# A change to a kernel

A Trainium2 kernel in raw Bass. Each change is traced through the code before it is run; then its result is given, and at the end why.

## The inputs

From the reference program:

~~~python
D_MODEL = 2048
BATCH = 1
SEQ = 256
DEPTH = 1
MIX_WIDTH = D_MODEL
DIFF_WIDTH = MIX_WIDTH // 2
MLA_WIDTH = MIX_WIDTH - DIFF_WIDTH
DIFF_HEAD_DIM = 64
DIFF_V_DIM = 2 * DIFF_HEAD_DIM
DIFF_HEADS = DIFF_WIDTH // DIFF_V_DIM
DIFF_ROT_DIM = DIFF_HEAD_DIM // 4
ROPE_THETA = 500000.0
LAMBDA_INIT_STD = 0.1
MLA_V_DIM = 128
MLA_HEADS = MLA_WIDTH // MLA_V_DIM
MLA_NOPE_DIM = 128
MLA_ROPE_DIM = 64
MLA_ROPE_THETA = 10000.0
Q_LORA_RANK = D_MODEL // 4
KV_LORA_RANK = D_MODEL // 8
D_FF = 4 * D_MODEL
Q_BLOCK = 128
NORM_EPS = 1e-6
N_MOD = 6
DIFF_Q_COLS = DIFF_HEADS * 2 * DIFF_HEAD_DIM
DIFF_K_COLS = DIFF_HEADS * 2 * DIFF_HEAD_DIM
DIFF_V_COLS = DIFF_HEADS * DIFF_V_DIM
IN_COLS = DIFF_Q_COLS + DIFF_K_COLS + DIFF_V_COLS + Q_LORA_RANK + KV_LORA_RANK + MLA_ROPE_DIM
HEAD_DIM = 128
MOBA_HEADS = 8
MOBA_BLOCK = 256
MOBA_TOPK = 3
DSA_HEADS = 8
IDX_HEADS = 16
IDX_DIM = 64
DSA_TOPK_MAX = 256
D_FF_2 = 4 * D_MODEL
ROPE_THETA_2 = 10000.0
Q_CHUNK = 32
RMS_EPS = 1e-6
def setup_inputs(seed=0):
    out = dict(first_inputs(seed))
    for name, value in second_inputs(seed + 1).items():
        if name != "x":
            out[name + "_2"] = value
    return out
def setup_inputs(seed=0):
    import zlib
    import numpy as np
    out = dict(_drawn_inputs(seed))
    spreads = {}
    factors = {'g_norm_mix': 5.476,
     'lambda_q1': 3.966,
     'lambda_k1': 5.527,
     'lambda_q2': 8.0,
     'lambda_k2': 8.0,
     'g_diff_sub': 4.765,
     'g_q_a': 8.0,
     'g_kv_a': 6.742,
     'g_norm_ffn': 2.827,
     'g_pre_mix_2': 2.905,
     'g_post_mix_2': 16.339,
     'g_pre_ffn_2': 49.662,
     'g_post_ffn_2': 89.151}
    for name, (base, spread) in spreads.items():
        noise = np.random.default_rng([zlib.crc32(name.encode()), seed]).standard_normal(out[name].shape)
        drawn = base * np.exp(spread * noise) if base else spread * noise
        out[name] = __import__('jax').numpy.asarray(drawn.astype(out[name].dtype))
    for name, factor in factors.items():
        out[name] = (out[name] * factor).astype(out[name].dtype)
    return out
~~~

## The kernel

This version passes the check below. Parts that the changes do not touch are left out, as marked.

~~~python
from contextlib import ExitStack
import numpy as np
import concourse.bass as bass
from concourse import mybir
ALU = mybir.AluOpType
ACT = mybir.ActivationFunctionType
AX = mybir.AxisListType
F32 = mybir.dt.float32
F32R = mybir.dt.float32r
I32 = mybir.dt.int32
P = 128
D = 2048
S = 256
QT = S // P
KT = D // P
EPS = 1e-6
HEADS = 8
# ... lines 18 to 58 left out
def constants():
# ... lines 60 to 81 left out
    parts = [("ident", np.eye(P)), ("ones", np.ones((P, P))), ("turn64", turn(64, 32)),
# ... lines 83 to 88 left out
    at, n = {}, 0
    for name, m in parts:
        at[name] = (n, n + m.shape[1])
        n += m.shape[1]
    return np.ascontiguousarray(np.concatenate([m for _, m in parts], 1).astype(np.float32)), at
# ... lines 94 to 103 left out
NORMS = [("mix", 16), ("qlat", 4), ("kvlat", 2), ("ffn", 16), ("final", 16), ("premix", 16), ("post", 16),
         ("preffn", 16), ("postffn", 16)]
SPLIT_NORMS = ("mix", "qlat", "kvlat", "ffn", "premix", "preffn")
def build(nc, A, out, at):
# ... lines 108 to 117 left out
    with ctx:
        def sb(name, shape, dt=F32):
            return ctx.enter_context(nc.sbuf_tensor(name, shape, dt))
        def sem(name):
            return ctx.enter_context(nc.semaphore(name))
        xT = sb("xT", [P, KT, S])
# ... lines 124 to 128 left out
        ada_ring = [sb(f"ada_ring{i}", [P, D // ADA]) for i in range(ADA)]
        cross = sb("cross", [P, 4, S])
        consts = sb("consts_sb", [P, at["inv_d"][1]])
# ... lines 132 to 138 left out
        tables = sb("tables", [P, 4, S])
        wi = sb("wi", [P, QT, IDX_HEADS])
        top8 = sb("top8", [P, QT, 8])
        work = sb("work", [P, 7, 4 * S])
        with nc.sbuf_tensor("proj", [P, 56, S], F32) as proj:
# ... lines 144 to 146 left out
        ps = ctx.enter_context(nc.psum_tensor("ps", [P, 8, 512], F32))
        def const(name):
            a, b = at[name]
            return consts[:, a:b]
        ident, ones = const("ident"), const("ones")
        index_relued = [work[:, t, :].rearrange("p (j n) -> p j n", n=S) for t in range(QT)]
        scores = [work[:, 3 + t, :].rearrange("p (j n) -> p j n", n=S) for t in range(QT)]
        pT = work[:, 5:7, :].rearrange("p t (j n) -> p t j n", n=S)
        ada_acc = lambda a: work[:, 2 * a:2 * a + 2, :].rearrange("p a n -> p (a n)")
        rstd = work[:, 6, 0:S]
        rstd2 = work[:, 6, S:2 * S]
        root_tmp = work[:, 6, 2 * S:3 * S]
        silu_wide = work[:, 2, 0:32 * KT].rearrange("p (k n) -> p k n", n=32)
        mod_rows = work[:, 2, NC:2 * NC]
        block_rows = [work[:, 3, 0:NC], mod_rows]
        diff_pT = work[:, 5, :].rearrange("p (k j n) -> p k j n", k=QT, j=2)
        pair_tiles = [[ada_ring[0][:, :], ada_ring[1][:, :]], [work[:, 0, :], work[:, 1, :]],
                      [proj[:, 36 + 4 * u:40 + 4 * u, :].rearrange("p t n -> p (t n)") for u in range(2)]]
        tok = lambda k: work[:, 6, QT * k:QT * k + QT]
        diagonal = work[:, 6, 2 * S:3 * S].rearrange("p (t n) -> p t n", t=QT)
        pair_wide = work[:, 2, 0:32 * KT].rearrange("p (k n) -> p k n", n=32)
        stat_rows = work[:, 6, S:2 * S]
        head_root, head_mean, head_tmp = (work[:, 6, k * HEADS * QT:(k + 1) * HEADS * QT] for k in range(3))
        vec_rows = work[:, 5, 0:512].rearrange("p (k n) -> p k n", n=P)
        lam_rows = work[:, 5, 512:768]
        lam_work = work[:, 5, 768:1024]
        pos_i = cross[0:1, 0, :].bitcast(I32)
        pos_f = cross[0:1, 1, :]
        pos = work[:, 4, 0:S]
        ang = [work[:, 4, (1 + k) * S:(2 + k) * S] for k in range(3)]
        norm_tmp, kv_norm_tmp = proj[:, 32:48, :], proj[:, 30:32, :]
        block_tmp = proj[:, 48:56, :]
        sq_sum, sq_piece = proj[:, 48:52, :], [proj[:, 52:56, :], cross]
        stat_piece = [sq_sum, cross[:, :, :], sq_piece[0], sq_sum]
        stat_cols = ps[:, 4, S:S + 2 * QT]
        start_ring = [[proj[:, 16 + 8 * k + 4 * t:20 + 8 * k + 4 * t, :].rearrange("p t n -> p (t n)") for t in range(2)] for k in range(4)]
        start_ring += pair_tiles[0:2]
        DQ, DK, DV, QL, KL, KPE, VM, QN, QR, KN = 0, 8, 16, 24, 28, 52, 24, 32, 40, 44
        MQ, MK, MV, SQ, SK, SV, QI = 0, 8, 16, 24, 32, 40, 48
        GATE = (48, 52, 8, 12, 16, 20, 32, 36)
# ... lines 187 to 192 stand in the diff
        ada_landed = [sem(f"ada_landed{i}") for i in range(ADA)]
        hi_ready, lo_ready, weights_used = sem("hi_ready"), sem("lo_ready"), sem("weights_used")
        group_out = sem("group_out")
        squared, ff_hi, gate_exp, gate_plus, gated = (sem(n) for n in ("squared", "ff_hi", "gate_exp", "gate_plus", "gated"))
        relued = sem("relued")
        ada_used, acc_cleared, seg_reduced, mod_ready = (sem(n) for n in ("ada_used", "acc_cleared", "seg_reduced", "mod_ready"))
        wide_ready, rows_summed, rows_copied = sem("wide_ready"), sem("rows_summed"), sem("rows_copied")
        SUMMED = {seg: k + 1 for k, seg in enumerate((4, 5, 6, 7, 8, 9, 10, 11))}
        SUM_BANK = {4: 5, 5: 4, 6: 5, 7: 6, 8: 6, 9: 4, 10: 6, 11: 4}
        TURN_BANK = {4: 7, 5: 7, 6: 4, 7: 5, 8: 7, 9: 4, 10: 7, 11: 7}
        SUM_ROWS = {4: proj[:, 8:10, :], 8: proj[:, 48:50, :], 9: work[:, 0, 0:NC], 10: work[:, 0, 0:NC], 11: work[:, 2, 0:NC]}
# ... lines 204 to 207 left out
        scale_landed = [sem(f"scale_landed{i}") for i in range(6)]
        pair_landed = [sem(f"pair_landed{i}") for i in range(PAIRS)]
        vecs_turned, vecs_ready, silu_exp = (sem(n) for n in ("vecs_turned", "vecs_ready", "silu_exp"))
        lam_exp_in, lam_exp, lam_row, lam_spread, lam_ready = (sem(n) for n in ("lam_exp_in", "lam_exp", "lam_row", "lam_spread", "lam_ready"))
        pos_ready, pos_spread, pos_copied, pool_step, angle_ready, sin_ready = (
            sem(n) for n in ("pos_ready", "pos_spread", "pos_copied", "pool_step", "angle_ready", "sin_ready"))
        x_turned, x_ready = sem("x_turned"), sem("x_ready")
        dve_link = sem("dve_link")
        sq_ready, sq_added, sum_spread, normed, n_hi, acts_ready = (
            sem(n) for n in ("sq_ready", "sq_added", "sum_spread", "normed", "n_hi", "acts_ready"))
        mean_ready, root_taken = sem("mean_ready"), sem("root_taken")
        rows_block, turned_block, mods_block = sem("rows_block"), sem("turned_block"), sem("mods_block")
        y_cleared = sem("y_cleared")
        stat_copied = sem("stat_copied")
        stat_ready, stat_read, rs_diagonal, rs_spread = (sem(n) for n in ("stat_ready", "stat_read", "rs_diagonal", "rs_spread"))
        x_updated = sem("x_updated")
        shift_step, shift_roped = sem("shift_step"), sem("shift_roped")
        turned, rope_step, roped, scored, masked, row_max, neg_max, exp_done, inv_sum, second_scaled, probs_ready = (
            sem(n) for n in ("turned", "rope_step", "roped", "scored", "masked", "row_max", "neg_max", "exp_done",
                             "inv_sum", "second_scaled", "probs_ready"))
        p_turned, pT_ready, pv_done, o_stored = (sem(n) for n in ("p_turned", "pT_ready", "pv_done", "o_stored"))
        dn_sq, dn_sum, dn_diagonal, dn_spread, dn_normed, dn_hi = (
            sem(n) for n in ("dn_sq", "dn_sum", "dn_diagonal", "dn_spread", "dn_normed", "dn_hi"))
# ... lines 231 to 237 stand in the diff
        block_chunks = [(c, g) for c in range(FULL // BLOCKS) for g in range(OPEN)]
        pair_after = {(PER_BLOCK + 3 + 27 * p // 9 if p < KT - MOVED else 44 + 18 * (p - KT + MOVED) // 15): p for p in range(2 * KT - MOVED)}
        PAIRS_AHEAD = sum(n < SUM_AT for n in pair_after)
        BLOCK_ROWS = 2 * BLOCKS
        TILES = 2 * KT // BLOCKS
        tiles_after = {1: (0,), 2: (1, 2), 3: (3,), 4: (4, 5), 5: (6,), 6: (7, 8), 7: (9, 10), 8: (11, 12), 9: (13, 14, 15)}
        half_lo = (16, 18, 19, 21, 22, 24, 29, 30, 32, 33, 34, 35)
        half_sum = [proj[:, 16 + 4 * u:20 + 4 * u, :].rearrange("p t n -> p (t n)") for u in range(ADA)]
        half_tiles = [proj[:, a:a + 4, :].rearrange("p t n -> p (t n)") for a in (24, 28, 32, 48)]
        half_landed = [sem(f"half_landed{i}") for i in range(RING)]
        half_used = sem("half_used")
# ... lines 249 to 278 left out
        for name, tiles in NORMS:
# ... lines 280 to 282 left out
        for name, tiles in NORMS:
# ... lines 284 to 292 left out
        norm_tiles = dict(NORMS)
        split0, count = {}, 0
        for name, tiles in NORMS:
# ... lines 296 to 299 left out
        stat_at = {name: k for k, name in enumerate(("ffn", "final", "post", "preffn", "postffn"))}
        stat0 = {name: 4 * k for name, k in stat_at.items()}
        norm_at = {name: i for i, (name, _) in enumerate(NORMS)}
        block = ctx.enter_context(nc.Block())
        @block.sync
        def _(sp):
            def load(dst, src):
                sp.dma_start(dst, src).then_inc(consts_landed, 16)
# ... lines 308 to 318 left out
            sp.dma_start(xtok(), A["x"][0].rearrange("(t p) d -> p t d", p=P)).then_inc(x_landed, 16)
            def block_tile(b, m):
                col = (m // 8 == 0) * D + b * 2 * NC
                n = TILES * b + m
                if n >= START:
                    sp.wait_ge(ada_used, ADA * (n - START + 1))
                for t in range(2):
                    row = (2 * (m % 8) + t) * P
                    sp.dma_start(start_ring[n % START][t], w_ada[0][row:row + P, col:col + 2 * NC]).then_inc(start_landed[n % START], 16)
            def chunk(n, d, *parts):
                if n >= RAW:
                    sp.wait_ge(lo_ready, n - RAW + 1 + d)
                for dst, src in parts:
                    sp.dma_start(dst, src).then_inc(raw_landed[n % RAW], 16)
# ... lines 333 to 336 left out
            def ada_half(h):
                k, u, half = h // ADA, h % ADA, D // ADA
                if h == RING - 1:
                    sp.wait_ge(acts_ready, split_done["mix"])
                elif h < RING:
                    sp.wait_ge(ada_used, ADA * 2 * KT)
                else:
                    sp.wait_ge(half_used, h - RING + 1)
                sp.dma_start(half_tiles[h % RING], w_ada[0][k * P:(k + 1) * P, 2 * D + u * half:2 * D + (u + 1) * half])\
                    .then_inc(half_landed[h % RING], 16)
            def ada_pair(p):
                if p < PAIRS - 1:
                    sp.wait_ge(ada_used, ADA * 2 * KT)
                else:
                    last = p - PAIRS + 1
                    sp.wait_ge(ada_used, ADA * (2 * KT + last + (MOVED if last > PAIRS_AHEAD else 0)))
                seg, k, half = 2 + (p + MOVED) // KT, (p + MOVED) % KT, D // ADA
                for u in range(2):
                    sp.dma_start(pair_tiles[p % PAIRS][u], w_ada[0][k * P:(k + 1) * P, seg * D + u * half:seg * D + (u + 1) * half])\
                        .then_inc(pair_landed[p % PAIRS], 16)
            def scale_half(m):
                k, u, half = m // 2, m % 2, D // ADA
                if m < 2:
                    sp.wait_ge(ada_used, ADA * 4 * KT)
                elif m < 4:
                    sp.wait_ge(scored, 8)
                elif m < 6:
                    sp.wait_ge(pv_done, 4)
                else:
                    sp.wait_ge(ada_used, ADA * 4 * KT + m - 5)
                sp.dma_start(scale_tiles[m % 6], w_ada[0][k * P:(k + 1) * P, 4 * D + u * half:4 * D + (u + 1) * half])\
# ... lines 368 to 375 left out
            def loop(phase, w, col, pairs, per=FULL):
                n0 = first[phase][0]
                with sp.Fori(0, pairs) as i:
# ... lines 379 to 423 left out
            def feed_forward(phase, w1, w2):
                n0 = first[phase][0]
                with sp.Fori(0, QUARTERS) as q:
                    with sp.Fori(0, 2) as i:
                        groups(n0, q * (8 * FULL) + i * (2 * FULL), w1, q * D + i * (2 * NC), FULL)
                    with sp.Fori(0, 2) as i:
# ... lines 430 to 436 left out
                n = first["ki2"][0] + c
                rows = w[:, CK * c:CK * c + CK, 14 * NC:14 * NC + 80]
                chunk(n, 0, (slot(n, 144)[:, :, IDX_DIM:144], rows), (slot(n, 144)[:, :, 0:IDX_DIM], rows[:, :, 0:IDX_DIM]))
            loop("qk2b", w, 6 * NC, 2)
            groups(first["v2b"][0], 0, w, 10 * NC, FULL)
            loop("gates", w, 14 * NC + 80, 4)
            loop("moba", tiled["w_moba_out_2"], 0, 2, HALF)
            loop("dsa", tiled["w_dsa_out_2"], 0, 2, HALF)
# ... lines 445 to 451 stand in the diff
        N_CONSTS = 16 * (1 + sum(len(r) for r in VEC_ROWS) + 4 + 1)
        @block.gpsimd
        def _(pool):
            step = [0]
            def segment(n0, w, seg):
                half = D // ADA
                def tile(k, d):
                    for u in range(ADA):
                        pool.wait_ge(ada_used, ADA * (k - 1) + u + 1 + d * ADA)
                        rows = slice(0, P) if isinstance(d, int) else bass.ds(d * P + (k - n0) * P, P)
                        pool.dma_start(ada_ring[u][:, :], w[rows, seg * D + u * half:seg * D + (u + 1) * half])\
# ... lines 463 to 466 left out
            def link(ins):
                step[0] += 1
                ins.then_inc(pool_step, 1)
                pool.wait_ge(pool_step, step[0])
# ... lines 471 to 478 left out
            for k, inv in enumerate(("inv_m", "inv_d")):
                link(nc.gpsimd.tensor_scalar(ang[0], pos, const(inv), None, ALU.mult))
                for s, lead in enumerate((0.25, 0.0)):
                    a = tables[:, 2 * k + s, :]
                    link(nc.gpsimd.tensor_scalar(ang[1], ang[0], 1 / TWO_PI, lead, ALU.mult, ALU.add))
                    link(nc.gpsimd.tensor_scalar(ang[1], ang[1], MAGIC, None, ALU.add))
                    link(nc.gpsimd.tensor_scalar(ang[1], ang[1], -MAGIC, None, ALU.add))
                    src = ang[0]
                    for c in (c1, c2, c3):
                        link(nc.gpsimd.tensor_scalar(ang[2], ang[1], -c, None, ALU.mult))
                        link(nc.gpsimd.tensor_tensor(a, src, ang[2], ALU.add))
                        src = a
                    link(nc.gpsimd.tensor_scalar(a, a, lead * TWO_PI, EDGE, ALU.add, ALU.min))
# ... lines 492 to 495 left out
            for s in range(5, 2 * N_MOD):
# ... lines 497 to 502 left out
                if s == 11:
                    pool.wait_ge(x_updated, 8)
# ... lines 505 to 509 left out
        def _(act):
            def split_chunk(n, d=0):
# ... lines 512 to 516 left out
                nc.scalar.activation(hi[n % SPLIT][:, :], raw[n % RAW][:, :], ACT.Copy).then_inc(hi_ready, 1)
            def group(n, g, per=FULL, d=0, dg=0, kind="plain", up=0, dup=0, tile=None, batches={}, after={}):
# ... lines 519 to 524 left out
                if kind == "up":
                    act.wait_ge(acts_ready, split_done["ffn" if up < 4 * QUARTERS else "preffn"])
                    act.wait_ge(squared, up + 1 + dup)
                    nc.scalar.activation(f_acts[:, tile, 0:S], cross[:, :, :], ACT.Copy).then_inc(ff_hi, 1)
# ... lines 529 to 554 left out
            def copy_stats(name):
                act.wait_ge(stat_read, stat0[name] + 4)
                nc.scalar.activation(stat_rows, ps[:, 4, 0:S], ACT.Copy).then_inc(stat_copied, 1)
            def warm_root():
                nc.scalar.activation(work[:, 6, 1000:1002], ones[:, 0:2], ACT.Sqrt)
# ... lines 560 to 569 left out
            def root(dst, mean):
                roots[0] += 1
                act.wait_ge(mean_ready, roots[0])
# ... lines 573 to 575 left out
            def norm_split(name, tile0=0, shift=None, tmp=norm_tmp):
                for q, (a, b) in enumerate(pieces_of(name)):
                    act.wait_ge(normed, split0[name] + q + 1)
                    if shift is None:
                        nc.scalar.activation(acts[:, tile0 + a:tile0 + b, 0:S], tmp[:, a:b, :], ACT.Copy).then_inc(n_hi, 1)
# ... lines 581 to 590 left out
            for t in range(QT):
                for q in range(4):
                    act.wait_ge(x_turned, 4 * t + q + 1)
                    nc.scalar.activation(xT[:, 4 * q:4 * q + 4, t * P:(t + 1) * P],
                                         ps[:, 4 * t + q, :].rearrange("p (j n) -> p j n", n=P), ACT.Copy).then_inc(x_ready, 1)
            act.wait_ge(x_ready, 4 * QT)
            for q in range(4):
                square("mix", q, xT)
            norm_root()
            def copy_rows(seg):
                act.wait_ge(ada_used, ADA * KT * (seg + 1))
                act.wait_ge(turned_block, BLOCK_ROWS) if seg == 2 else act.wait_ge(seg_reduced, seg - 2)
                nc.scalar.activation(mod_rows, ps[:, 6, :], ACT.Copy).then_inc(rows_copied, 1)
            def copy_block(i):
# ... lines 605 to 607 left out
                nc.scalar.activation(block_rows[i % 2], ps[:, 6 + i % 2, :], ACT.Copy).then_inc(rows_block, 1)
# ... lines 609 to 634 left out
            nc.scalar.activation(tables[:, :, :], tables[:, :, :], ACT.Sin).then_inc(sin_ready, 1)
# ... lines 636 to 643 left out
            def diff_pT_copy(i, t):
                act.wait_ge(p_turned, 2 * i + t + 1)
                nc.scalar.activation(diff_pT[:, :, :, t * P:(t + 1) * P],
                                     ps[:, (7, 4)[t], :].rearrange("p (k j n) -> p k j n", k=QT, j=2), ACT.Copy).then_inc(pT_ready, 1)
# ... lines 648 to 659 left out
            def copy_sums(*segs):
                for seg in segs:
                    act.wait_ge(rows_summed, SUMMED[seg])
                    nc.scalar.activation(SUM_ROWS[seg], ps[:, SUM_BANK[seg], :], ACT.Copy).then_inc(rows_copied, 1)
# ... lines 664 to 668 left out
            group(n0 + FULL, g0 + 1, after=diff_step(1, {3: lambda: copy_rows(2)}))
# ... lines 670 to 674 left out
            def last_diff():
                diff_store(3)
                copy_rows(3)
            def head_squares():
                act.wait_ge(o_stored, 4)
                for h in range(2):
                    nc.scalar.activation(work[:, h, :], proj[:, DQ + 4 * h:DQ + 4 * h + 4, :], ACT.Square).then_inc(dn_sq, 1)
            def head_hi():
                for h in range(2):
                    act.wait_ge(dn_normed, h + 1)
                    nc.scalar.activation(acts[:, 4 * h:4 * h + 4, 0:S], work[:, 4 + h, :].rearrange("p (j n) -> p j n", n=S), ACT.Copy).then_inc(dn_hi, 1)
# ... lines 686 to 700 left out
            def mla_pT_copy(i, t):
                act.wait_ge(p_turned, MLA0 + 2 * i + t + 1)
                nc.scalar.activation(pT[:, :, :, t * P:(t + 1) * P], mla_banks(i, t).rearrange("p k (j n) -> p k j n", n=P), ACT.Copy)\
                    .then_inc(pT_ready, 1)
            def mla_hi(i):
                act.wait_ge(pv_done, KINDS["mla"][0] + i + 1)
                nc.scalar.activation(acts[:, 8 + 4 * i:12 + 4 * i, 0:S], mla_out(i), ACT.Copy).then_inc(o_hi, 1)
# ... lines 708 to 714 left out
            def step_pT_copy(i, t):
                act.wait_ge(p_turned, 2 * (STEP0 + i) + t + 1)
                nc.scalar.activation(pT[:, 0:t + 1, :, t * P:(t + 1) * P],
                                     step_banks(i, t)[:, 0:t + 1, :].rearrange("p k (j n) -> p k j n", n=P), ACT.Copy).then_inc(pT_ready, 1)
            def step_store(i):
                act.wait_ge(pv_done, STEP0 + i + 1)
                nc.scalar.activation(proj[:, QUERY[i]:QUERY[i] + 4, :], step_out(i), ACT.Copy).then_inc(o_stored, 1)
# ... lines 722 to 724 left out
            def heads_hi(i):
                act.wait_ge(weights_used, first["moba"][0] - FULL + 2 * i + 2)
                act.wait_ge(o_stored, 4 + i + 1)
                nc.scalar.activation(acts[:, 4 * i:4 * i + 4, 0:S], proj[:, QUERY[i]:QUERY[i] + 4, :], ACT.Copy).then_inc(o_hi, 1)
            def gated_hi(q):
# ... lines 730 to 732 left out
                nc.scalar.activation(acts[:, 4 * q:4 * q + 4, 0:S], proj[:, GATE[q]:GATE[q] + 4, :], ACT.Copy).then_inc(o_hi, 1)
            def output_square(q):
                act.wait_ge(group_out, first["out1"][1] + OUT1[out1_done[q]][0] + 1)
                piece_square("ffn", q, xT)
# ... lines 737 to 749 left out
            root(tok(0), tok(1))
            act.wait_ge(mod_ready, 3)
            norm_split("ffn", shift=3)
            def feed_forward(phase, up0, name, src):
# ... lines 754 to 765 left out
                if phase == "ff1":
                    for u in range(4):
                        group(n0 + (8 * e + u) * FULL, g0 + 8 * e + u, kind="up", up=up0 + 4 * e + u, tile=slice(4 * u, 4 * u + 4),
# ... lines 769 to 772 left out
            feed_forward("ff1", 0, "final", xT)
            copy_stats("final")
            root(tok(0), tok(1))
            root(tok(3), tok(1))
# ... lines 777 to 801 left out
                n0, g0 = first[phase]
                for q in range(4):
                    hooks = {1: lambda: heads_hi(3)} if phase == "moba" and q == 0 else {}
                    if phase == "dsa" and q:
                        hooks = {2: lambda q=q: gated_hi(q - 1)}
                    group(n0 + q * HALF, g0 + q, HALF, after=hooks)
            gated_hi(3)
            squared_groups("o2", "post", y, warm=True)
# ... lines 810 to 829 stand in the diff
            V = nc.vector
            def link(ins):
                links[0] += 1
                ins.then_inc(dve_link, 1)
                dve.wait_ge(dve_link, links[0])
            def split_chunk(n, d=0):
                if n >= END:
                    return
# ... lines 838 to 840 left out
            def ada(u, n, place, d=0, dcol=None):
                col = n % KT + KT * (n // KT >= N_MOD)
                col = silu[:, bass.ds((d if dcol is None else dcol) + col, 1)]
                part = work[:, bass.ds(place + u, 1), :]
                dve.wait_ge(ada_landed[u], 16 * (n - 5 * KT + 1) + d * 16)
                dve.wait_ge(ada_used, ADA * (n - 1) + u + 1 + d * ADA)
                V.scalar_tensor_tensor(part, ada_ring[u][:, :].unsqueeze(1), col, part, ALU.mult, ALU.add).then_inc(ada_used, 1)
# ... lines 848 to 852 left out
            def finish_row(seg):
                dve.wait_ge(seg_reduced, seg - 1)
                b = VEC["b_ada"] + seg * KT
                V.tensor_tensor(mods[:, seg * KT:(seg + 1) * KT].rearrange("p (j c) -> p j c", c=4),
                                ps[:, TURN_BANK.get(seg, 7), :].rearrange("p (c j n) -> p n j c", c=4, j=4)[:, 0],
                                vecs[:, b:b + KT].rearrange("p (j c) -> p j c", c=4), ALU.add).then_inc(mod_ready, 1)
# ... lines 859 to 883 left out
            def residual(tiles, gate):
                def run(left):
                    for j, tile in enumerate(tiles):
                        last = V.scalar_tensor_tensor(xT[:, tile, :], left[:, j, :], mod(gate, tile), xT[:, tile, :], ALU.mult, ALU.add)
# ... lines 888 to 898 left out
            def down(tile):
                def run(left):
                    V.tensor_tensor(y[:, tile, :], y[:, tile, :], left, ALU.add).then_inc(group_out, 1)
                return run
            def gates(tile, k):
                def run(left):
                    dve.wait_ge(gate_exp, k + 1)
                    V.tensor_scalar(cross[:, :, :], cross[:, :, :], 1.0, None, ALU.add).then_inc(gate_plus, 1)
# ... lines 907 to 913 left out
            def add_gated(tile, other, k):
                def run(left):
# ... lines 916 to 918 left out
                    V.tensor_tensor(proj[:, tile, :], proj[:, tile, :], cross[:, :, :], ALU.add).then_inc(group_out, 1)
# ... lines 920 to 922 left out
            def add_squares(name, q):
                dve.wait_ge(sq_ready, piece0[name] + q + 1)
                if q:
                    if adds0[name] + q > 1:
                        dve.wait_ge(sq_added, adds0[name] + q - 1)
                    V.tensor_tensor(sq_sum, sq_sum, sq_piece[q % 2][:, :, :], ALU.add).then_inc(sq_added, 1)
            def root(name, bank=4):
                dve.wait_ge(sum_spread, norm_at[name] + 1)
                inverse_root(ps[:, bank, 0:S], 1.0 / (norm_tiles[name] * P), rstd, rstd2, root_tmp)
            roots = [0]
            def inverse_root(total, share, dst, mean, tmp):
                roots[0] += 1
                V.tensor_scalar(mean, total, share, EPS, ALU.mult, ALU.add).then_inc(mean_ready, 1)
                dve.wait_ge(root_taken, roots[0])
                link(V.reciprocal(dst, dst))
                dve.wait_ge(mean_ready, roots[0])
                link(V.scalar_tensor_tensor(tmp, mean, -0.5, dst, ALU.mult, ALU.mult))
                link(V.tensor_tensor(tmp, tmp, dst, ALU.mult))
                link(V.scalar_tensor_tensor(dst, tmp, 1.5, dst, ALU.add, ALU.mult))
            spreads = [0]
            def spread_root(col):
                if spreads[0]:
                    dve.wait_ge(rs_spread, spreads[0])
                spreads[0] += 1
                V.tensor_tensor(diagonal, ident.unsqueeze(1).to_broadcast([P, QT, P]), col.unsqueeze(2).to_broadcast([P, QT, P]), ALU.mult)\
                    .then_inc(rs_diagonal, 1)
# ... lines 949 to 956 left out
            def norm_split(name, src, scale, shift, r):
                pieces, p0 = pieces_of(name), split0[name]
                def low(q):
                    a, b = pieces[q]
                    dve.wait_ge(n_hi, p0 + q + 1)
                    for t in range(a, b):
                        last = V.scalar_tensor_tensor(acts[:, t, S:2 * S], norm_tmp[:, t, :], shift(t),
                                                      acts[:, t, 0:S].bitcast(F32), ALU.add, ALU.subtract)
# ... lines 965 to 974 left out
            def scale_cols(k, g, seg):
                link(V.scalar_tensor_tensor(cols[:, k, :], mods[:, seg * KT:(seg + 1) * KT], 1.0, vecs[:, VEC[g]:VEC[g] + KT],
                                            ALU.add, ALU.mult))
# ... lines 978 to 981 left out
            def rope(x, cos, sin, bank=4):
# ... lines 983 to 989 left out
                V.tensor_tensor(x, x, cross[:, 0:n, :], ALU.add).then_inc(roped, 1)
                dve.wait_ge(roped, k + 1)
            shifts = [0]
            def rope_shifted(x, cos, sin, half):
# ... lines 994 to 1003 left out
                V.tensor_tensor(x, x, cross[:, 0:n, :], ALU.add).then_inc(shift_roped, 1)
# ... lines 1005 to 1011 left out
            V.tensor_reduce(lam_work[0:1, 128:130], lam_work[0:1, 0:128].rearrange("p (a n) -> p a n", a=2), AX.X, ALU.add).then_inc(lam_exp_in, 1)
# ... lines 1013 to 1021 left out
            V.tensor_scalar(lam_work[0:1, 133:134], lam_work[0:1, 132:133], -LAMBDA_INIT, None, ALU.add).then_inc(lam_row, 1)
# ... lines 1023 to 1029 left out
            def finish_block(i):
                dve.wait_ge(turned_block, i + 1)
                at = (i % 2 == 0) * KT + 8 * (i // 2)
                ins = V.tensor_tensor(mods[:, at:at + 8], ps[:, 6 + i % 2, 0:8], vecs[:, VEC["b_ada"] + at:VEC["b_ada"] + at + 8], ALU.add)
# ... lines 1034 to 1053 left out
            def ada_half(h):
# ... lines 1055 to 1059 left out
                else:
                    dve.wait_ge(half_used, h - 1)
                    V.scalar_tensor_tensor(part, tile, col, part, ALU.mult, ALU.add).then_inc(half_used, 1)
# ... lines 1063 to 1160 left out
            def scale_ada(m):
# ... lines 1162 to 1167 left out
                else:
                    V.scalar_tensor_tensor(part, tile, col, part, ALU.mult, ALU.add).then_inc(ada_used, 1)
# ... lines 1170 to 1211 left out
            def step_max(i, t):
# ... lines 1213 to 1217 left out
                V.tensor_tensor(scores[t][:, :, 0:k], step_banks(i, t).rearrange("p b (j n) -> p (b j) n", n=S)[:, :, 0:k], spread(mask, 4), ALU.add).then_inc(masked, 1)
# ... lines 1219 to 1275 left out
            dve.wait_ge(stat_ready, stat_at["ffn"] + 1)
            inverse_root(stat_cols[:, 0:QT], 1.0 / D, tok(0), tok(1), tok(2))
            spread_root(tok(0))
            dve.wait_ge(mod_ready, 3)
            dve.wait_ge(rs_spread, 1)
            norm_split("ffn", xT, ffn_scale[0], lambda t: mod(3, t), ps[:, 5, 0:S])
# ... lines 1282 to 1304 left out
            def middle_segments():
# ... lines 1306 to 1309 left out
                premix.append(scale_cols(2, "g_pre_mix_2", 7))
                link(V.tensor_tensor(cols[:, 2, :], cols[:, 2, :], vecs[:, VEC["g_final"]:VEC["g_final"] + KT], ALU.mult))
                g_final = vecs[:, VEC["g_final"]:VEC["g_final"] + KT].unsqueeze(2).to_broadcast([P, KT, 16])
                V.memset(pair_wide[:, :, 0:16], 1.0)
                link(V.tensor_tensor(pair_wide[:, :, 16:32], g_final, g_final, ALU.mult))
# ... lines 1315 to 1323 left out
            for u in range(4):
                group(n0 + (8 * e + u) * FULL, g0 + 8 * e + u, out=up(slice(4 * u, 4 * u + 4), 4 * e + u, 0),
                      after=gate_halves(u, {} if u else {5: middle_segments}))
            def add_partial(q):
                for t in range(4 * q, 4 * q + 4):
                    last = V.scalar_tensor_tensor(xT[:, t, :], y[:, t, :], mod(5, t), xT[:, t, :], ALU.mult, ALU.add)
                link(last)
            squared_groups("ff1", "final", 8 * e + 4, lambda q: (), lambda q: residual(range(4 * q, 4 * q + 4), 5),
                           lambda q: gate_halves(4 + q, {5: lambda: add_partial(q)}))
            dve.wait_ge(stat_ready, stat_at["final"] + 1)
            sums = stat_cols.rearrange("p (t a) -> p t a", a=2)
            inverse_root(sums[:, :, 0], 1.0 / D, tok(0), tok(1), tok(2))
            link(V.tensor_tensor(tok(4), tok(0), tok(0), ALU.mult))
            link(V.tensor_tensor(tok(4), tok(4), sums[:, :, 1], ALU.mult))
            inverse_root(tok(4), 1.0 / D, tok(3), tok(1), tok(2))
            link(V.tensor_tensor(tok(3), tok(3), tok(0), ALU.mult))
            spread_root(tok(3))
            dve.wait_ge(rs_spread, 2)
            spread_root(tok(0))
            norm_split("premix", xT, premix[0], lambda t: mod(6, t), ps[:, 5, 0:S])
            dve.wait_ge(acts_ready, split_done["premix"])
            dve.wait_ge(rs_spread, 3)
            def final_update(q):
                def run():
                    for t in range(4 * q, 4 * q + 4):
                        last = V.scalar_tensor_tensor(xT[:, t, :], xT[:, t, :], vec("g_final", t), ps[:, 4, 0:S], ALU.mult, ALU.mult)
                    last.then_inc(x_updated, 1)
                return run
            causal = [const("causal")[:, t * S:(t + 1) * S] for t in range(QT)]
            index = [tables[:, t, :] for t in range(QT)]
            def index_sum(b):
# ... lines 1355 to 1357 left out
                for j in range(4):
# ... lines 1359 to 1361 left out
                    V.scalar_tensor_tensor(score, index_relued[b % 2][:, j, 0:reach(t)], wi[:, t, h:h + 1], score,
                                           ALU.mult, ALU.add).then_inc(ix_summed, 1)
# ... lines 1364 to 1382 left out
            def index_keys(left):
                V.tensor_copy(tables[:, 3, :], left[:, 0, :])
                V.tensor_scalar(tables[0:IDX_HEADS, 2, :], left[0:IDX_HEADS, 2, :], IDX_SCALE, None, ALU.mult).then_inc(group_out, 1)
            group(n0, g0, tiles=3, out=index_keys, middle=lambda: rope_shifted(proj[:, QI + 4:QI + 8, :], cos64, sin64, 32))
            def start_index():
                rope_shifted(tables[:, 3:4, :], cos64, sin64, 32)
# ... lines 1389 to 1391 left out
                for t in range(QT):
                    link(V.tensor_scalar(index[t][:, 0:reach(t)], causal[t][:, 0:reach(t)], NEG_INDEX / NEG, None, ALU.mult))
# ... lines 1394 to 1399 left out
            for g in range(2 * STEPS):
# ... lines 1401 to 1410 left out
                group(n0 + g * FULL, g0 + g, out=gates(slice(GATE[g], GATE[g] + 4), g), after=hooks)
            n0, g0 = first["moba"]
            for q in range(4):
                group(n0 + q * HALF, g0 + q, HALF, out=times_gate(slice(GATE[q], GATE[q] + 4)), adas=[(10 * KT + q, 4, 0)],
                      after={2: lambda: heads_low(3)} if q == 0 else {})
            n0, g0 = first["dsa"]
            for q in range(4):
                group(n0 + q * HALF, g0 + q, HALF, out=add_gated(slice(GATE[q], GATE[q] + 4), slice(GATE[4 + q], GATE[4 + q] + 4), q),
                      adas=[(10 * KT + 4 + q, 4, 0)], after={3: lambda q=q: gated_low(q - 1)} if q else {})
            gated_low(3)
            def post_cols(g, seg, k):
                link(V.tensor_tensor(cols[:, k, :], mods[:, seg * KT:(seg + 1) * KT], vecs[:, VEC[g]:VEC[g] + KT], ALU.mult))
            def scale_piece(name, g, q, k):
                dve.wait_ge(sq_ready, piece0[name] + q + 1)
# ... lines 1425 to 1431 stand in the diff
                spread_root(tok(0))
                dve.wait_ge(rs_spread, spreads[0])
                for q in range(4):
                    tile = slice(4 * q, 4 * q + 4)
                    link(V.tensor_tensor(y[:, tile, :], y[:, tile, :], spread(ps[:, bank, 0:S], 4), ALU.mult))
                    V.tensor_tensor(xT[:, tile, :], xT[:, tile, :], y[:, tile, :], ALU.add).then_inc(x_updated, 1)
            post_cols("g_post_mix_2", 8, 3)
            g0 = first["o2"][1]
            def output_after(q):
                hooks = {4: lambda: scale_piece("post", g0 + q - 1, q - 1, 3)} if q else {}
# ... lines 1442 to 1444 left out
            squared_groups("o2", "post", 0, lambda q: [(10 * KT + 8 + (0, 3, 5)[q] + k, 4, 0) for k in range((3, 2, 2)[q])] if q < 3 else (),
                           lambda q: plain(y[:, 4 * q:4 * q + 4, :]), output_after)
            scale_piece("post", g0 + 3, 3, 3)
            post("post", 5)
# ... lines 1449 to 1451 left out
            dve.wait_ge(stat_ready, stat_at["preffn"] + 1)
            inverse_root(stat_cols[:, 0:QT], 1.0 / D, tok(0), tok(1), tok(2))
            spread_root(tok(0))
            dve.wait_ge(rs_spread, spreads[0])
            norm_split("preffn", xT, scale, lambda t: mod(9, t), ps[:, 5, S:2 * S])
# ... lines 1457 to 1464 left out
            def last_segment():
                finish_row(11)
                dve.wait_ge(mod_ready, 10)
                post_cols("g_post_ffn_2", 11, 5)
            def down_after(q):
                hooks = {4: lambda: scale_piece("postffn", g0 + 8 * e + 4 + q - 1, q - 1, 5)} if q else {}
                if q == 1:
                    hooks[0] = last_segment
# ... lines 1473 to 1479 stand in the diff
            def idle_products(n, bank=0):
                for _ in range(n):
                    M(ps[:, bank, :], ident, consts[:, 0:NC], start=True, stop=True)
            def line_pad(waits):
                for _ in range(waits):
                    pe.wait_ge(consts_landed, N_CONSTS)
            def free(g, dg=0):
                if g >= 2:
# ... lines 1488 to 1492 left out
            def group(n, g, per=FULL, d=0, dg=0, src=acts, tile0=0, width=NC, places=(0, 1, 2, 3), fresh=None, middle=None, batches={},
# ... lines 1494 to 1496 left out
                for c in range(per):
# ... lines 1498 to 1501 left out
                    for t in range(CK):
# ... lines 1503 to 1505 left out
                        for j, at in enumerate(places):
                            js = slice(j * P, min((j + 1) * P, width))
                            last = product(h[:, t, js], l[:, t, js], src[:, tile0 + k, :], out[0:js.stop - js.start, at, :],
                                           k == 0 and at % 2 == 0, k == CK * per - 1 and (at % 2 == 1 or at + 1 not in places))
# ... lines 1510 to 1567 left out
            def turn_sums(*segs, ready=None):
                pe.wait_ge(rows_copied, 2 + SUMMED[segs[-1]])
                pe.wait_ge(mod_ready, ready or segs[0] - 2)
                for seg in segs:
                    for c in range(4):
                        last = nc.tensor.transpose(ps[:, TURN_BANK[seg], c * P:(c + 1) * P], SUM_ROWS[seg][:, c * P:(c + 1) * P], ident)
# ... lines 1574 to 1586 left out
            for k, rows in enumerate(VEC_ROWS):
                m = sum(r for _, r in rows)
                last = nc.tensor.transpose(ps[:, 0, n:n + m], vec_rows[0:m, k, :], ident[0:m, 0:m])
# ... lines 1590 to 1599 left out
            for t in range(QT):
                for q in range(4):
                    for j in range(4):
                        last = nc.tensor.transpose(ps[:, 4 * t + q, j * P:(j + 1) * P], xtok()[:, t, (4 * q + j) * P:(4 * q + j + 1) * P], ident)
# ... lines 1604 to 1741 left out
            def head_sums():
                for h in range(2):
                    pe.wait_ge(dn_sq, h + 1)
                    for c in range(HEADS * QT // 2):
                        at = h * HEADS * QT // 2 + c
# ... lines 1747 to 1794 left out
            def gather_stats(name):
                width = 2 if name == "final" else 1
                pe.wait_ge(stat_copied, stat_at[name] + 1)
# ... lines 1798 to 1800 left out
                last.then_inc(stat_ready, 1)
# ... lines 1802 to 1841 left out
            for p, (g, q, c) in enumerate(OUT1):
# ... lines 1843 to 1851 left out
                for t in range(CK):
                    k = CK * c + t
                    for j in range(4):
                        js = slice(j * P, (j + 1) * P)
# ... lines 1856 to 1860 left out
            def step_scores(i, t):
# ... lines 1862 to 1871 left out
                for j in range(4):
                    at = (j // 2) * S
                    last = M(b[:, j % 2, at:at + reach(t)], proj[:, QUERY[i] + j, t * P:(t + 1) * P], proj[:, KEYS[i] + j, 0:reach(t)],
                             start=True, stop=True)
                last.then_inc(scored, 1)
            def step_turn(i, t):
                pe.wait_ge(probs_ready, 2 * (STEP0 + i) + t + 1)
                b = step_banks(i, t)
                for kt in range(t + 1):
                    for j in range(4):
                        last = nc.tensor.transpose(b[:, kt, j * P:(j + 1) * P], scores[t][:, PLACE[j], kt * P:(kt + 1) * P], ident)
# ... lines 1883 to 1892 left out
            def step_hooks(i):
                def at_0():
                    if i == 0:
                        pe.wait_ge(x_updated, 4)
# ... lines 1897 to 1901 left out
            def spread_root(out):
                spreads[0] += 1
                pe.wait_ge(rs_diagonal, spreads[0])
                M(out, ones, diagonal.rearrange("p t n -> p (t n)"), start=True, stop=True).then_inc(rs_spread, 1)
            idle_products(4)
# ... lines 1907 to 1909 left out
            idle_products(2)
            line_pad(32)
            spread_root(ps[:, 5, 0:S])
            idle_products(3)
            line_pad(32)
            def idle_turns():
                for j in range(4):
                    nc.tensor.transpose(ps[:, 7, j * P:(j + 1) * P], ident, ident)
# ... lines 1918 to 1942 left out
            idle_products(5)
            piece_stats("final", 3)
            gather_stats("final")
            idle_products(4)
            spread_root(ps[:, 5, 0:S])
            spread_root(ps[:, 4, 0:S])
            def index_batch(b):
# ... lines 1950 to 1954 left out
                for j in range(4):
                    h = h0 + j
                    r = slice(IDX_DIM * (h % 2), IDX_DIM * (h % 2 + 1))
                    at = (j // 2) * S
                    last = M(ps[:, 6 + j % 2, at:at + reach(t)], proj[r, QI + h // 2, t * P:(t + 1) * P], tables[r, 3, 0:reach(t)],
# ... lines 1960 to 1975 left out
            def start_index():
                pe.wait_ge(group_out, first["ki2"][1] + 1)
                for t in range(QT):
                    last = nc.tensor.transpose(ps[:, 6, t * IDX_HEADS:(t + 1) * IDX_HEADS], tables[0:IDX_HEADS, 2, t * P:(t + 1) * P],
                                               ident[0:IDX_HEADS, 0:IDX_HEADS])
# ... lines 1981 to 1990 left out
            loop("dsa", 2, HALF, 8, fresh={0: (o_split, 6), 4: (o_split, 7)})
            n0, g0 = first["o2"]
            for q in range(4):
                group(n0 + FULL * q, g0 + q, fresh={4 * b: (o_split, 8 + b) for b in range(4)} if q == 0 else None,
                      after={4: lambda: piece_stats("post", q - 1)} if q else {})
            idle_products(3, 2)
            piece_stats("post", 3)
            gather_stats("post")
# ... lines 1999 to 2024 stand in the diff
        "g_pre_ffn_2", "g_post_ffn_2", "w_ff1_2", "w_ff2_2"]
def kernel(**inputs):
    import concourse.bacc as bacc
    from concourse.bass_utils import run_bass_kernel_spmd
    nc = bacc.Bacc("TRN2", target_bir_lowering=False, num_devices=1)
    arrays, aps = {}, {}
    table, at = constants()
# ... lines 2032 to 2036 left out
    out = nc.dram_tensor("out", (1, S, D), F32, kind="ExternalOutput").ap()
    build(nc, aps, out, at)
    r = run_bass_kernel_spmd(nc, [arrays], core_ids=[0])
    return r.results[0]["out"]
~~~

## The check

Each version is built for the chip and then run in the instruction-level simulator with its race detector on. The run must end, and the outputs must be finite and agree with the reference within bounds. A version can fail by a data race, a semaphore race, a deadlock, NaN or inf, wrong values, a read of memory that it has not written, or a refusal by the build. The simulator fills memory that was never written with NaN and refuses most reads of bytes that still belong to an earlier tile.

## Change 1, to the kernel above

~~~diff
--- before.py
+++ after.py
@@ -187,6 +187,12 @@
         vtok = lambda tile: proj[:, tile:tile + 8, :].rearrange("p (t a) n -> p t (a n)", t=QT)
         xtok = lambda: proj[:, 0:16, :].rearrange("p (t a) n -> p t (a n)", t=QT)
         out_tok = proj[:, 16:32, :].rearrange("p (t a) n -> p t (a n)", t=QT)
+        x_rows = [work[:, 3 + q, :].rearrange("p (t n) -> p t n", t=QT) for q in range(3)]
+        x_rows.append(tables[:, :, :].rearrange("p (t a) n -> p t (a n)", t=QT))
+        ROOTS = len(NORMS) + 1
+        END_BANK = ((2, 3), (5, 6), (7, 0), (1, 4))
+        def x_bank(q, t):
+            return ps[:, 2 * (q % 2) + t, :]
         consts_landed, x_landed, out_stored = sem("consts_landed"), sem("x_landed"), sem("out_stored")
         raw_landed = [sem(f"raw_landed{i}") for i in range(RAW)]
         start_landed = [sem(f"start_landed{i}") for i in range(START)]
@@ -231,7 +237,8 @@
         o_hi, o_split = sem("o_hi"), sem("o_split")
         wi_turned, wi_copied, ix_scored, ix_relu, ix_summed = (
             sem(n) for n in ("wi_turned", "wi_copied", "ix_scored", "ix_relu", "ix_summed"))
-        y_turned, y_copied = sem("y_turned"), sem("y_copied")
+        x_rows_turned, x_rows_copied = sem("x_rows_turned"), sem("x_rows_copied")
+        y_scaled, y_turned, out_ready = sem("y_scaled"), sem("y_turned"), sem("out_ready")
         PARTS = {first[p][0] + c: k for p, k in (("kvlat", 2), ("qb", 4), ("ki2", 2)) for c in range(FULL)}
         FIRST = OPEN * FULL
         PER_BLOCK = FIRST // BLOCKS
@@ -445,7 +452,7 @@
             loop("o2", tiled["w_o_2"], 0, 2)
             feed_forward("ff2", tiled["w_ff1_2"], tiled["w_ff2_2"])
             for q in range(4):
-                sp.wait_ge(y_copied, QT * (q + 1))
+                sp.wait_ge(out_ready, QT * (q + 1))
                 sp.dma_start(out[0][:, q * NC:(q + 1) * NC].rearrange("(t p) n -> p t n", p=P), out_tok[:, :, q * NC:(q + 1) * NC])\
                     .then_inc(out_stored, 16)
             sp.wait_ge(out_stored, 16 * 4)
@@ -810,20 +817,26 @@
             copy_stats("post")
             root(tok(0), tok(1))
             copy_sums(10)
+            def copy_rows(q, t):
+                act.wait_ge(x_rows_turned, QT * q + t + 1)
+                nc.scalar.activation(x_rows[q][:, t, :], x_bank(q, t), ACT.Copy).then_inc(x_rows_copied, 1)
             for q in range(4):
                 act.wait_ge(x_updated, 4 + q + 1)
                 piece_square("preffn", q, xT)
+                if q < 2:
+                    copy_rows(q, 0)
+                    copy_rows(q, 1)
             copy_stats("preffn")
+            copy_rows(2, 0)
             root(tok(0), tok(1))
+            copy_rows(2, 1)
+            copy_rows(3, 0)
+            copy_rows(3, 1)
             act.wait_ge(mod_ready, 9)
             norm_split("preffn", shift=9)
             feed_forward("ff2", 4 * QUARTERS, "postffn", y)
             copy_stats("postffn")
             root(tok(0), tok(1))
-            for q in range(4):
-                for t in range(QT):
-                    act.wait_ge(y_turned, QT * q + t + 1)
-                    nc.scalar.activation(out_tok[:, t, q * 512:(q + 1) * 512], ps[:, 4 * t + q, :], ACT.Copy).then_inc(y_copied, 1)
         @block.vector
         def _(dve):
             links = [0]
@@ -1425,7 +1438,10 @@
                 dve.wait_ge(group_out, g + 1)
                 for t in range(4 * q, 4 * q + 4):
                     last = V.tensor_scalar(y[:, t, :], y[:, t, :], cols[:, k, t:t + 1], None, ALU.mult)
-                link(last)
+                if name == "postffn":
+                    last.then_inc(y_scaled, 1)
+                else:
+                    link(last)
             def post(name, bank):
                 dve.wait_ge(stat_ready, stat_at[name] + 1)
                 inverse_root(stat_cols[:, 0:QT], 1.0 / D, tok(0), tok(1), tok(2))
@@ -1473,7 +1489,14 @@
                 return hooks
             squared_groups("ff2", "postffn", 8 * e + 4, lambda q: (), lambda q: down(slice(4 * q, 4 * q + 4)), down_after)
             scale_piece("postffn", g0 + 8 * e + 7, 3, 5)
-            post("postffn", 7)
+            dve.wait_ge(stat_ready, stat_at["postffn"] + 1)
+            inverse_root(stat_cols[:, 0:QT], 1.0 / D, tok(0), tok(1), tok(2))
+            for q in range(4):
+                at = slice(q * 512, (q + 1) * 512)
+                for t in range(QT):
+                    dve.wait_ge(y_turned, QT * q + t + 1)
+                    V.scalar_tensor_tensor(out_tok[:, t, at], ps[:, END_BANK[q][t], :], tok(0)[:, t:t + 1], x_rows[q][:, t, :], ALU.mult, ALU.add)\
+                        .then_inc(out_ready, 1)
         @block.tensor
         def _(pe):
             M = nc.tensor.matmul
@@ -1999,26 +2022,42 @@
             idle_products(2, 2)
             spread_root(ps[:, 5, 0:S])
             sum_rows(10, 2)
+            def turn_x(q, t):
+                if q > 1:
+                    pe.wait_ge(x_rows_copied, QT * (q - 2) + t + 1)
+                for j in range(4):
+                    last = nc.tensor.transpose(x_bank(q, t)[:, j * P:(j + 1) * P], xT[:, 4 * q + j, t * P:(t + 1) * P], ident)
+                last.then_inc(x_rows_turned, 1)
             for q in range(4):
-                idle_products(1, 2)
+                pe.wait_ge(x_updated, 4 + q + 1)
+                turn_x(q, 0)
+                if q < 3:
+                    turn_x(q, 1)
                 piece_stats("preffn", q)
                 if q == 0:
                     turn_sums(10)
             gather_stats("preffn")
-            idle_products(2, 2)
+            turn_x(3, 1)
+            idle_products(1, 6)
             spread_root(ps[:, 5, S:2 * S])
-            idle_products(1, 2)
+            idle_products(1, 6)
+            pe.wait_ge(x_rows_copied, QT * 4)
             feed_forward("ff2", "preffn", lambda q: {4: lambda: piece_stats("postffn", q - 1)} if q
                          else {3: lambda: sum_rows(11, 0), 6: lambda: turn_sums(11)})
+            def turn_y(q, t):
+                for j in range(4):
+                    last = nc.tensor.transpose(ps[:, END_BANK[q][t], j * P:(j + 1) * P], y[:, 4 * q + j, t * P:(t + 1) * P], ident)
+                last.then_inc(y_turned, 1)
+            pe.wait_ge(y_scaled, 3)
+            for q, t in ((0, 0), (0, 1), (1, 0), (1, 1), (2, 0)):
+                turn_y(q, t)
             piece_stats("postffn", 3)
+            turn_y(2, 1)
             gather_stats("postffn")
-            spread_root(ps[:, 7, 0:S])
-            for q in range(4):
-                pe.wait_ge(x_updated, 8 + q + 1)
-                for t in range(QT):
-                    for j in range(4):
-                        last = nc.tensor.transpose(ps[:, 4 * t + q, j * P:(j + 1) * P], xT[:, 4 * q + j, t * P:(t + 1) * P], ident)
-                    last.then_inc(y_turned, 1)
+            pe.wait_ge(y_scaled, 4)
+            turn_y(3, 0)
+            pe.wait_ge(mean_ready, ROOTS)
+            turn_y(3, 1)
 _INS = ["x", "c", "positions", "w_ada", "b_ada", "g_norm_mix", "w_in", "lambda_q1", "lambda_k1", "lambda_q2", "lambda_k2",
         "g_diff_sub", "g_q_a", "w_q_b", "g_kv_a", "w_kv_b", "w_out", "g_norm_ffn", "w_ff1", "w_ff2", "g_final", "c_2",
         "w_ada_2", "b_ada_2", "g_pre_mix_2", "g_post_mix_2", "w_in_2", "w_moba_out_2", "w_dsa_out_2", "w_o_2",
~~~

### Trace

1. Hunks in order.
   - Names: `x_rows[0..2]` = `work` rows 3, 4, 5; `x_rows[3]` = `tables`; `ROOTS` = 10; `END_BANK`; `x_bank` = banks 0 to 3.
   - Semaphores: `y_copied` goes; `x_rows_turned`, `x_rows_copied`, `y_scaled`, `out_ready` arrive.
   - SP: output stores wait on `out_ready`.
   - ACT: eight `copy_rows(q, t)` from `x_bank` into `x_rows`; the final output copies go.
   - DVE: `scale_piece` increments `y_scaled` for `postffn`; `post("postffn", 7)` becomes `inverse_root` plus eight fused multiply-adds into `out_tok`.
   - PE: `turn_x` before ff2, idle products moved to bank 6, `turn_y` at the end, the last `spread_root` removed.

2. Shapes. `work[:, 3 + q, :]` is 1024 wide, so t=2 gives [128, 2, 512]. `tables` [128, 4, 256] also becomes [128, 2, 512]. Four transposes of 128 columns fill one bank of 512 fp32. In the final instruction only the first operand is PSUM, `x_rows` is SBUF, and the scalar is a [128, 1] column, so it is legal on VectorE.

3. Are `work` 3 to 5 and `tables` free when ACT writes them? Segment 10 accumulates with place 4, hence `work` 4 and 5, and is read by `sum_rows(10, 2)` on PE before `turn_x`. The Trainium skill's TensorE page says matmuls complete in program order, so `x_rows_turned` follows those reads; ACT also passes `copy_sums(10)` first. Segment 11 is summed with `sum_rows(11, 0)`, which by `ada_acc` is `work` 0 and 1; `SUM_ROWS[11]` is row 2; `tok`, `stat_rows`, `diagonal` are row 6. The rope and index readers of `tables` precede o2 on DVE and PE, and `x_updated` >= 5 comes after them. The unprinted ff2 lines show no other use that can be named. Free.

4. `x_updated`: `final_update` gives 4 and `post("post")` gives 5 to 8. `turn_x(0)` waits 5, `turn_x(3)` waits 8, each after tiles 4q to 4q+3 of `xT` are written. No later DVE write to `xT` remains now that the last `post` is gone.

5. Banks 0 to 3 in `turn_x`. The o2 results were evacuated on DVE before its `post`. (0,0) to (1,1) take banks 0, 1, 2, 3. (2,0) waits `x_rows_copied` >= 1, (2,1) >= 2, (3,0) >= 3, (3,1) >= 4, and ACT copies in that same order, so each bank's prior reader has finished. ff2 starts after `pe.wait_ge(x_rows_copied, QT * 4)`, which is 8. Idle products moved to bank 6, whose reader `copy_sums(10)` is covered by the `rows_copied` wait in `turn_sums(10)`.

6. Can PE and ACT block each other? ACT does q=0 square, copies 1 and 2; q=1 square, copies 3 and 4; squares 2 and 3; `copy_stats`; copy 5; root; copies 6 to 8. PE at q=3 needs three copies, which need only x turns 1 to 3. Copy 5 needs turn 5, issued at q=2. The ACT root needs DVE's mean, which needs `gather_stats`; that stands before `turn_x(3, 1)` and needs only `stat_copied`. Copies 7 and 8 need turns 7 and 8, and neither turn waits for more than four copies. No cycle.

7. Python scope: ACT rebinds `copy_rows` to two arguments. The printed one-argument calls, `copy_rows(2)` and `copy_rows(3)`, run in the diff stage earlier, and segments 4 to 11 go through `copy_sums`. DVE makes `at` a local name, and the printed uses inside its helpers define their own. Neither breaks.

8. Does `turn_y(0, 0)` into bank 2 overwrite ff2's last group? The bank choice in `group` is not printed. However, the o2 tail issues `idle_products(3, 2)` right after its last group, before that group must be evacuated, so the passing kernel implies o2's last group sits in banks 0 and 1. ff2 has 32 groups after it, so its last group has the same parity: banks 0 and 1. Its third down group used 2 and 3, and `scale_piece` for q=2 follows `group_out` of that group, so `y_scaled` >= 3 frees banks 2 and 3.

9. The other end banks. Bank 5 held the preffn spread, read by DVE's `norm_split` long before. Bank 6 held idle products. Bank 7 held `turn_sums(11)`, read by `finish_row(11)` at q=1 on DVE, before `y_scaled` reaches 3. Bank 0 for (2,1) comes after `piece_stats("postffn", 3)`, whose squares need the last `down` result; its own wait line is unprinted, but it consumes those squares. Bank 1 comes after `y_scaled` >= 4.

10. Bank 4 for (3,1) holds `stat_cols`. PE waits `mean_ready` >= `ROOTS`. `inverse_root` calls: mix, qlat, kvlat make 3; the diff head norm 1; ffn 1; final 2, one being premix; post, preffn, postffn 3. That is 10, equal to 9 + 1. The tenth increment sits on the instruction that reads `stat_cols`, and the ACT read of bank 4 finished before `gather_stats`. The bank is free exactly there.

11. Is `y` stable under `turn_y`? Squares are read before scaling by the `sq_ready` wait. `y_scaled` 3 covers tiles 0 to 11 while `down` still writes tiles 12 to 15, disjoint bytes. Dropping `link` there leaves no DVE reader of the scaled tiles of `y`. The old end wrote `out_tok` while later `y` pieces were in use, so the two do not overlap.

12. Final arithmetic: y times its column, transposed, times `tok(0)` per token, plus x by token. This equals the old residual. `tok(0)` is closed by the last `link` in `inverse_root`. `y_turned` rises in (q, t) order, matching `QT * q + t + 1`; `x_rows` is ordered through the wait of 8 on PE. SP waits 2, 4, 6, 8 on `out_ready`. The removed DVE `spread_root` and PE `spread_root` go as a pair, so spread counts agree.

13. Forecast: no fault appears. The riskiest access is the transpose into bank 4, closed by `pe.wait_ge(mean_ready, ROOTS)`; next is bank 2, closed by `pe.wait_ge(y_scaled, 3)` with the parity in step 8. Remaining doubt lies in unprinted ff2 lines. The version should pass.

Verdict before the run: it passes the check (chance of passing: 86 in 100).

### Result

The version passed the check.

## Why change 1 passed

A near version failed with a data race:

~~~text
RaceCondition: Single-core race (core 0)
WRITE(proj) without proper synchronization with prior op WRITE(y) which is DVE instruction #1591, but this WRITE is only synchronized with DVE instructions through #1588.
Prior Instruction I-7769 : DVE TensorTensor out=[dt.float32@y_set+2048:[[4096, 128], [1, 1024]]] in=[dt.float32@y_set+2048:[[4096, 128], [1, 1024]], dt.float32@ps_set+2560:[[4096, 128], [0, 4], [1, 256]]] op=AluOpType.mult  update:S[dve_link]++1
[cut]
~~~

From that version to this one:

~~~diff
--- before.py
+++ after.py
@@ -188,7 +188,8 @@
         xtok = lambda: proj[:, 0:16, :].rearrange("p (t a) n -> p t (a n)", t=QT)
         out_tok = proj[:, 16:32, :].rearrange("p (t a) n -> p t (a n)", t=QT)
-        x_rows = proj[:, 0:16, :].rearrange("p (t a) n -> p t (a n)", t=QT)
+        x_rows = [work[:, 3 + q, :].rearrange("p (t n) -> p t n", t=QT) for q in range(3)]
+        x_rows.append(tables[:, :, :].rearrange("p (t a) n -> p t (a n)", t=QT))
         ROOTS = len(NORMS) + 1
-        END_BANK = ((0, 1), (5, 6), (7, 2), (3, 4))
+        END_BANK = ((2, 3), (5, 6), (7, 0), (1, 4))
         def x_bank(q, t):
             return ps[:, 2 * (q % 2) + t, :]
@@ -819,5 +820,5 @@
             def copy_rows(q, t):
                 act.wait_ge(x_rows_turned, QT * q + t + 1)
-                nc.scalar.activation(x_rows[:, t, q * 512:(q + 1) * 512], x_bank(q, t), ACT.Copy).then_inc(x_rows_copied, 1)
+                nc.scalar.activation(x_rows[q][:, t, :], x_bank(q, t), ACT.Copy).then_inc(x_rows_copied, 1)
             for q in range(4):
                 act.wait_ge(x_updated, 4 + q + 1)
@@ -1495,5 +1496,5 @@
                 for t in range(QT):
                     dve.wait_ge(y_turned, QT * q + t + 1)
-                    V.scalar_tensor_tensor(out_tok[:, t, at], ps[:, END_BANK[q][t], :], tok(0)[:, t:t + 1], x_rows[:, t, at], ALU.mult, ALU.add)\
+                    V.scalar_tensor_tensor(out_tok[:, t, at], ps[:, END_BANK[q][t], :], tok(0)[:, t:t + 1], x_rows[q][:, t, :], ALU.mult, ALU.add)\
                         .then_inc(out_ready, 1)
         @block.tensor
~~~

The place most easily broken is the home of the x rows, since ACT fills them while DVE's `post("post", 5)` still works. Here they lie in `work` rows 3 to 5 and `tables`. The deciding code is `x_rows = [work[:, 3 + q, :]...` with the `tables` append.

The near version used `proj[:, 0:16, :]`. Its message pairs WRITE(proj) with a prior WRITE(y), so y shares bytes with proj. The prior op multiplies `y_set+2048`, 1024 wide: tiles 8 to 11, the q=2 multiply, by `ps_set+2560`, bank 5. The writer is likely `copy_rows(0, 1)`: with t=1 it starts at element 2048 of those rows. Its order stems from `x_updated` 5, the q=0 add, which fits "only synchronized with DVE instructions through #1588" against #1591 two pieces on. The y declaration is left out, so equal bases are likely, not printed.

Now ACT's copies touch no y bytes, so `x_updated` 5 suffices. The rule, that a write needs an ordering with every earlier write to the same bytes, comes from the message. The `END_BANK` order also differs: with (0, 1) first, a turn after `y_scaled` 3 would likely enter the last group's banks. That fault is not run.

On a chip. No chip run of this version is shown, and a pass in the simulator leaves that open.

The trace in hindsight. The forecast was right. Step 3 decided it: it asked whether the new row buffers are free when ACT writes them. Steps 4 and 5 closed the turn side, with waits of 5 to 8 on `x_updated` and of 1 to 4 on `x_rows_copied`; step 10's count of ten means also stands. 

Steps 3, 8 and 9 rest partly on left-out lines: the ff2 body, the bank choice in `group`, and the waits of `piece_stats`. Step 10 counts mix, qlat, kvlat and head-norm calls on DVE that are not printed. Step 11 inferred that y and `out_tok` are disjoint; it did not see that y lies over proj, which the near message shows. The simulator pass settles these doubts for the checker.

To carry over. When a change parks data in a buffer early, list every name that shares those bytes and check that the wait before the write covers the last access of each, not just the piece being copied.
